# A change to a kernel

A Trainium2 kernel in Tile. Each change is traced through the code before it is run; then its result is given, and at the end why.

## The inputs

From the reference program:

~~~python
D_MODEL = 1024
BATCH = 1
SEQ = 512
DEPTH = 2
N_MEM = 256
HEAD_DIM = 64
ROPE_THETA = 500000.0
ROPE_DIM = HEAD_DIM // 4
NORM_EPS = 1e-6
NEG_INF = -1e30
ATTN_Q_BLOCK = 128
A_HEADS = 6
MOBA_BLOCK = 256
MOBA_TOPK = 3
MOBA_Q_BLOCK = 64
B_HEADS = 6
B_LORA_W = 32
B_LORA_A = 32
RWKV_GN_EPS = 64e-5
C_HEADS = 4
C_VDIM = 2 * HEAD_DIM
D_HEADS = 4
D_CHUNK = 64
M_HEADS = 4
A_W = A_HEADS * HEAD_DIM
B_W = B_HEADS * HEAD_DIM
C_W = C_HEADS * C_VDIM
D_W = D_HEADS * HEAD_DIM
M_W = M_HEADS * HEAD_DIM
MIX_W_EVEN = A_W + B_W + M_W
MIX_W_ODD = C_W + D_W + M_W
B_SHIFT_W = 3 * B_W + B_LORA_W + B_LORA_A
EVEN_SIZES = (A_W, A_W, A_W, A_W, B_SHIFT_W, B_W, M_W, M_W)
ODD_SIZES = (2 * C_HEADS * HEAD_DIM, 2 * C_HEADS * HEAD_DIM, C_W, C_W, D_W, D_W, D_W, D_W, M_W, M_W)
EVEN_IN = sum(EVEN_SIZES)
ODD_IN = sum(ODD_SIZES)
N_EVEN = (DEPTH + 1) // 2
N_ODD = DEPTH // 2
kernel_name = 'hybrid_moba_rwkv7_diffattn_hgrn2'
F32 = jnp.float32
~~~

## The kernel

This version passes the check below. Parts that the changes do not touch are left out, as marked.

~~~python
import math
from contextlib import ExitStack, contextmanager
import numpy as np
import concourse.bass as bass
import concourse.tile as tile
from concourse import mybir
from concourse._compat import with_exitstack
F32 = mybir.dt.float32
F32R = mybir.dt.float32r
I32 = mybir.dt.int32
AF = mybir.ActivationFunctionType
OP = mybir.AluOpType
AX = mybir.AxisListType
PSUM = bass.MemoryType.PSUM
P = 128
D = 1024
S = 512
NM = 256
NT = S // P
KC = D // P
WCOL = 256
EPS = 1e-6
PE_ = 50
PW_ = 500000
PN_ = 600000
PD_ = 1000000
# ... lines 27 to 36 stand in the diff
LAM_INIT = 0.8 - 0.6 * math.exp(-0.3 * 1)
CDEC = math.exp(-0.5)
RSQ_MAGIC = float(0x5F3759DF - 2 ** 31)
RSQ_C = (0.433312995322703, -1.4448411359116249, 0.938308384716311)
EV = dict(qkv=0, ga=1152, r=1536, k=1920, v=2304, lora=2688, gb=2752, qm=3136, gm=3392)
OD = dict(qk=0, vc=1024, gc=1536, qd=2048, fd=2304, idd=2560, gd=2816, qm=3072, gm=3328)
PRM = {}
def _prm_layout():
    c = 0
    for name, n in (("ln0", 8), ("ln1", 8), ("mg0", 8), ("mg1", 8), ("mu", 9), ("mul", 1), ("w0", 3), ("a0", 3),
                    ("kk", 3), ("ka", 3), ("rk", 3), ("lng", 3), ("lnb", 3), ("sub", 1), ("dgn", 1),
                    ("mq0", 1), ("mq1", 1), ("mk0", 1), ("mk1", 1), ("aq", 1), ("ak", 1), ("cq", 1), ("ck", 1),
                    ("g16", 64), ("lam", 256)):
        PRM[name] = (c, n)
        c += n
    return c
NPRM = _prm_layout()
def pack_params(i):
    out = np.zeros((P, NPRM), np.float32)
    def put(name, a):
        c, n = PRM[name]
        a = np.asarray(a, np.float32)
        out[:a.shape[0], c:c + n] = a
# ... lines 60 to 71 left out
    for name, key in (("w0", "b_w0"), ("a0", "b_a0"), ("kk", "b_k_k"), ("ka", "b_k_a"), ("rk", "b_r_k"),
# ... lines 73 to 84 left out
def shape_consts():
    parts = []
    def add(name, a):
        a = np.asarray(a, np.float32)
        a = a.reshape(P, -1)
        CST[name] = (sum(p.shape[1] for p in parts), a.shape[1])
        parts.append(a)
    r = np.arange(P)
    add("ident", np.eye(P))
    pos = np.arange(S, dtype=np.float32)
# ... lines 95 to 102 left out
    sg = np.where(r < 64, -1.0, 1.0)[:, None]
    add("mr", (s64 <= t64) * sg)
    add("sg", sg)
    same = lambda m: s64 // m == t64 // m
    add("lu", np.stack([s64 <= t64, s64 >= t64, s64 < t64, s64 > t64], 1))
    add("lev", np.stack([same(2 * m) & ~same(m) for m in (1, 2, 4, 8, 16, 32)], 1))
    add("tri2", np.stack([same(m) & np.where((s64 // m) % 2 == 0, t64 <= s64, t64 >= s64)
                          for m in (2, 4, 8, 16, 32)], 1))
    add("i64", s64 == t64)
    s32, t32 = (r % 32)[:, None], np.arange(32)[None, :]
    lev = [(s32 // (2 * m) == t32 // (2 * m)) & (s32 % (2 * m) < m) & (t32 % (2 * m) >= m) for m in (1, 2, 4, 8, 16)]
    add("bo", (r[:, None] // 64 == r[None, :] // 64))
    add("bo2", (r[:, None] // 64 == np.arange(2)[None, :]))
    add("hlev", np.stack([lev[4], lev[3], lev[2], lev[1], s32 == t32, lev[0]], 1))
# ... lines 117 to 120 left out
def tile_trunk(ctx, tc, x_in, memT_in, w_mem, e_w_in, e_w_out, o_w_in, o_w_out, ln_g, w2_in, a2_in,
               prm_in, cst_in, out):
    nc = tc.nc
    V, A, G, T = nc.vector, nc.scalar, nc.gpsimd, nc.tensor
    cp = ctx.enter_context(tc.tile_pool(name="cp", bufs=1))
    wp = ctx.enter_context(tc.tile_pool(name="wp", bufs=2))
    sp = ctx.enter_context(tc.tile_pool(name="sp", bufs=2))
    ps = ctx.enter_context(tc.tile_pool(name="ps", bufs=2, space=PSUM))
    def tl(pool, shape, name, dt=F32, **kw):
        return pool.tile(shape, dt, tag=name, name=name, **kw)
    tn = [0]
    def pj(name="pj"):
        if name == "t":
            tn[0] ^= 1
            name = f"t{tn[0]}"
        return ps.tile([P, 512], F32, tag=name, name=name, bufs=2 if name == "pj" else 1)
    sps = [None]
    def s2(name="s"):
        return sps[0].tile([P, 2, 512], F32, tag=name, name=name)
# ... lines 140 to 151 left out
    def C(name, j=None):
        return cst[name] if j is None else cst[name][:, j:j + 1]
    def R(name, j=None):
        c, n = PRM[name]
        return prm[:, c:c + n] if j is None else prm[:, c + j:c + j + 1]
    tc.cur_priority = 0
    act_hi = tl(cp, [P, KC, S], "act_hi", F32R)
    act_lo = tl(cp, [P, KC, S], "act_lo", F32R)
# ... lines 160 to 162 left out
        V.tensor_tensor(t, r, r, op=OP.mult)
        V.scalar_tensor_tensor(t, t, RSQ_C[0], y, op0=OP.mult, op1=OP.mult)
        V.scalar_tensor_tensor(t, t, RSQ_C[1], t, op0=OP.add, op1=OP.mult)
        V.scalar_tensor_tensor(r, t, RSQ_C[2], r, op0=OP.add, op1=OP.mult)
        V.tensor_tensor(t, r, r, op=OP.mult)
        V.scalar_tensor_tensor(t, t, 4.0, y, op0=OP.mult, op1=OP.mult)
        V.scalar_tensor_tensor(r, t, -3.0, r, op0=OP.add, op1=OP.mult)
    def weights(segs, k0=0, nk=KC):
        n = sum(w for _, _, w in segs)
        hi = tl(wp, [P, KC, WCOL], "hi", F32R)
        lo = tl(wp, [P, KC, WCOL], "lo", F32R)
        for ka in range(k0, k0 + nk, 4):
# ... lines 175 to 201 left out
    def projN(hi, lo, c0, n, i, ah, al, done, ks=range(KC)):
# ... lines 203 to 216 left out
    def chunk(segs, body, k0=0, nk=KC, hot=False):
        if hot:
            hi, lo = weights(segs, k0, nk)
        else:
            with band("w"):
                hi, lo = weights(segs, k0, nk)
# ... lines 223 to 244 left out
    def mem_load(l, mp):
        memT = tl(mp, [P, KC, NM], "memT")
        src = memT_in.rearrange("(k p) t -> p k t", p=P)
# ... lines 248 to 257 left out
    def mem_first(mp):
        memT = tl(mp, [P, KC, NM], "memT")
        src = memT_in.rearrange("(k p) t -> p k t", p=P)
# ... lines 261 to 279 left out
    def mem_first_k(mp, memT, w):
        kn = tl(mp, [P, 2, NM], "kn")
        sq = tl(mp, [P, 2, NM], "ksq")
# ... lines 283 to 289 left out
    def mem_stat(mp, memT):
        sq = tl(mp, [P, NM], "msq")
        V.tensor_tensor(memT, memT, memT, op=OP.mult)
# ... lines 293 to 298 left out
        V.tensor_tensor(mss, mrs, mrs, op=OP.mult)
    def mem_k(l, mp, mh, ml):
        kn = tl(mp, [P, 2, NM], "kn")
        sq = tl(mp, [P, 2, NM], "ksq")
# ... lines 303 to 317 left out
    def mem_norm(l, kn, sq):
# ... lines 319 to 323 left out
        V.tensor_tensor(ss, ss, b(mss), op=OP.mult)
        V.tensor_scalar(ss, ss, 1.0 / 64, EPS, op0=OP.mult, op1=OP.add)
        rsqrt(f(ss), f(r), 8, "m")
        V.tensor_tensor(r, r, b(mrs), op=OP.mult)
        kv = kn.rearrange("p i (h d) -> p (i h) d", d=64)
# ... lines 329 to 336 left out
        A.activation(km, t, AF.Identity, scale=R(f"mk{l}"))
# ... lines 338 to 359 left out
        A.activation(th, o, AF.Tanh, scale=0.5)
        V.scalar_tensor_tensor(dst, th, 1.0, o, op0=OP.add, op1=OP.mult)
# ... lines 362 to 378 left out
        A.activation(dst[0], t, AF.Identity, scale=gcol)
        V.scalar_tensor_tensor(dst[1], t, gcol, dst[0].bitcast(F32), op0=OP.mult, op1=OP.subtract)
# ... lines 381 to 392 left out
    def softmax_unit(ap, qT, kT, i):
# ... lines 394 to 397 left out
        rs = tl(sp, [P, 2], "rs")
# ... lines 399 to 406 left out
        V.scalar_tensor_tensor(sg, o, half, sg, op0=OP.mult, op1=OP.mult)
    evac_n = dict.fromkeys(EVP, 0)
    def evac(dst, src, kind="d"):
        evac_n[kind] += 1
        if EVP[kind][evac_n[kind] % len(EVP[kind])] == "A":
            A.activation(dst, src, AF.Copy)
        else:
            V.tensor_copy(dst, src)
    def attn_causal_pair(ap, qT, kT, v, v0, q, sg):
        PT = [tl(ap, [P, 13, P], "PT") for _ in range(2)]
        st = {}
        def scores(i):
            pr, rs = softmax_unit(ap, qT[q % 2], kT[q % 2], i)
# ... lines 420 to 444 left out
    def attn_mem_pair(ap, l, qmT, kmT, q, sg):
        PT = [tl(ap, [P, 10 if l else 13, P], "PT") for _ in range(2)]
        st = {}
        def scores(i0):
            s = s2()
            sv = s.rearrange("p a (i m) -> p a i m", m=NM)
# ... lines 451 to 454 left out
            rs = tl(sp, [P, 4], "mrs4")
# ... lines 456 to 490 left out
    def out_proj(w, x, k0, nk, last=False):
        for c in range(4):
            def body(hi, lo, c=c):
                for i in range(NT):
                    def done(o, i=i):
                        cs = slice(256 * c, 256 * c + 256)
                        V.tensor_tensor(x[i][:, cs], o, x[i][:, cs], op=OP.add)
                        if last and c > 1:
                            cs = slice(0, 768) if c == 2 else cs
                            nc.sync.dma_start(oi[i][:, cs], x[i][:, cs])
                    projN(hi, lo, 0, 256, i, act_hi, act_lo, done, range(k0, k0 + nk))
            chunk([(w, 256 * c, 256)], body, k0, nk)
    def pipeline(units):
        due = {}
        n = 0
        while n < len(units) or due:
            if n < len(units):
                first, later = units[n]
# ... lines 509 to 514 left out
    def nat_chunk(w, wc, n, nat, c0, heads=(), hot=False):
        def body(hi, lo):
            sst = [tl(sp, [P, NT * nh], f"qss{nh}", bufs=3) for _, nh, _ in heads]
            for i in range(NT):
                def done(o, i=i):
                    evac(nat[:, i, c0:c0 + n], o)
                    if not heads:
                        return
                    sq = tl(sp, [P, 4, 64], "sq", bufs=1)
                    for (h0, nh, _), ss in zip(heads, sst):
                        for h in range(nh):
                            A.activation(sq[:, h0 + h], o[:, 64 * (h0 + h):64 * (h0 + h + 1)], AF.Square,
                                         accum_out=ss[:, i * nh + h:i * nh + h + 1])
                projN(hi, lo, 0, n, i, act_hi, act_lo, done)
            with band("n"):
                for (h0, nh, tab), ss in zip(heads, sst):
                    nat_norm(nat, c0 + 64 * h0, nh, tab, ss)
        chunk([(w, wc, n)], body, hot=hot)
    def gate_chunk(w, segs):
        def body(hi, lo):
            for z, (_, d) in enumerate(segs):
                projT(hi, lo, z * P, P, lambda o, d=d: gate(d, o))
# ... lines 537 to 539 left out
    def bcast_row(dst, src):
        nc.sync.dma_start(dst, bass.AP(tensor=src.tensor, offset=src.offset, ap=[[0, P], [1, D]]))
    def pool(ph, name, bufs=1, **kw):
        return ph.enter_context(tc.tile_pool(name=name, bufs=bufs, reuse_waits="tile", **kw))
    ew, ow = e_w_in, o_w_in
    st0 = ExitStack()
    n0 = pool(st0, "n0")
    sg0 = [tl(n0, [P, S], f"sg{3 + j}") for j in range(3)]
# ... lines 548 to 553 left out
    def make_tabs(names):
        for n in names:
            j = ("aq", "ak", "cq", "ck").index(n)
            g16 = prm[:, PRM["g16"][0] + 16 * j:PRM["g16"][0] + 16 * j + 16]
            for c in ("cosx", "sinx"):
                tabs[n, c] = tb = tl(cp, [P, NT, 16], f"tab{n[1]}{c}")
                G.tensor_tensor(tb, C(c).rearrange("p (i d) -> p i d", d=16),
                                g16[:, None, :].to_broadcast([P, NT, 16]), op=OP.mult)
    with ExitStack() as ph:
# ... lines 563 to 572 left out
        for h in range(2):
            t = pj("t")
            T.matmul(t, one_row, grow[:, 512 * h:512 * h + 512], start=True, stop=True)
            A.activation(gb[:, 512 * h:512 * h + 512], t, AF.Copy)
        A.activation(mss[:, 0:1], ones, AF.Tanh)
        memT, msq, wm = mem_first(mp)
        kn, sq = mem_first_k(mp, memT, wm[0])
        nc.sync.dma_start(xt[0], xi[0])
        nc.sync.dma_start(xt[1], xi[1])
        load_cst(cp, "ident", "rope")
        ident = C("ident")
# ... lines 584 to 598 left out
        for m in range(2):
            V.tensor_tensor(lscr, lamv[:, 2 * m], lamv[:, 2 * m + 1], op=OP.mult)
            V.tensor_reduce(lam2[:, m:m + 1], lscr, axis=AX.X, op=OP.add)
        A.activation(lam2, lam2, AF.Exp)
        V.tensor_tensor(nlam, lam2[:, 1:2], lam2[:, 0:1], op=OP.subtract)
        V.tensor_scalar(nlam, nlam, -LAM_INIT, None, op0=OP.add)
        with band("n"):
            mem_norm(0, kn, sq)
# ... lines 607 to 609 left out
    hw0 = col("hw0", 6)
    V.tensor_scalar(hw0, prm[:, PRM["w0"][0]:PRM["w0"][0] + 6], 0.5, None, op0=OP.mult)
    oka = col("oka", 3)
    V.tensor_scalar(oka, R("ka"), -0.5, 1.0, op0=OP.mult, op1=OP.add)
    hka = col("hka", 3)
    V.tensor_scalar(hka, R("ka"), 0.5, None, op0=OP.mult)
    ncd = col("ncd")
    V.memset(ncd, -0.5 * CDEC)
    gq = {}
    for n, sgn in (("aq", -0.125), ("ak", 1.0), ("cq", -0.125), ("ck", 1.0)):
        g = col("g" + n)
        tmp = col("t" + n)
        V.tensor_scalar(tmp, C("rope", 0), sgn, None, op0=OP.mult)
        V.tensor_scalar(g, C("rope", 1), R(n), sgn, op0=OP.mult, op1=OP.mult)
        V.tensor_tensor(g, g, tmp, op=OP.add)
        gq[n] = g
    for n in ("mq0", "mq1"):
        g = col("g" + n)
        V.tensor_scalar(g, R(n), -0.125, None, op0=OP.mult)
        gq[n] = g
    subg = col("sub")
# ... lines 631 to 820 stand in the diff
        V.tensor_scalar(vv, vv, 1.0 / 64, 64e-5, op0=OP.mult, op1=OP.add)
# ... lines 822 to 833 stand in the diff
        sg = [None] * 3 + sg0 + [None] * 2
        with ExitStack() as ph:
            rp = pool(ph, "rp")
            psum_pool(ph, "psr", 1)
            load_cst(rp, "mr", "bo2")
# ... lines 839 to 860 stand in the diff
                def body(hi, lo):
                    c0 = 0
                    for (n, q), (_, _, m) in zip(ch, segs):
                        def done(o, n=n, q=q, m=m):
                            if n == "l":
                                lr = tl(sp, [64, S], "th")
                                shift(o, lr, R("mul"), omu[:, 9:10], 64)
                                A.activation(lr[0:32], lr[0:32], AF.Tanh)
                                for m in range(2):
                                    z, y = (slice(32 * (m ^ j), 32 * (m ^ j) + 32) for j in range(2))
                                    A.activation(lor[z, m], lr[z], AF.Copy)
                                    V.tensor_tensor(lor[y, m], lr[z], lor[z, m].bitcast(F32), op=OP.subtract)
# ... lines 873 to 884 stand in the diff
                chunk(segs, body)
            def va45(o):
                vTs = tl(sp, [P, S], "th")
                A.activation(vTs, o, AF.Copy)
                t = pj()
                for i in range(NT):
                    T.transpose(t[:, i * P:(i + 1) * P], vTs[:, i * P:(i + 1) * P], ident)
                evac(nat0[:, :, 1024:1152], t.rearrange("p (i t) -> p i t", t=P))
# ... lines 893 to 903 stand in the diff
                r2=lambda: bs_chunk([("r", 2), ("k", 2)]), v2=lambda: bs_chunk([("v", 2)]),
                q1=lambda: qkv(1), q2=lambda: qkv(2), q3=lambda: qkv(3),
                g0=lambda: gate_chunk(ew, [(EV["gb"], sg[3]), (EV["gb"] + P, sg[4])]),
                g1=lambda: chunk([(ew, EV["gb"] + 256, P), (ew, EV["qkv"] + 1024, P)], gb2va),
                qm=lambda: nat_chunk(ew, EV["qm"], 256, qn0, 0, [(0, 4, None)]))
# ... lines 909 to 915 stand in the diff
        x1p = pool(ctx, "x1p", side="right")
        for i in range(NT):
            t = tl(x1p, [P, D], f"x1{i}")
            nc.sync.dma_start(t, xi[i])
            x1.append(t)
        with ExitStack() as ph:
            np_ = pool(ph, "np")
            psum_pool(ph, "psa", 2)
            ap = pool(ph, "ap", 4)
            qT = parts(np_, "qT")
            kT = parts(np_, "kT")
            qmT = parts(np_, "qmT")
            for j in (0, 1, 2, 6, 7):
                sg[j] = tl(np_, [P, S], f"sg{j}")
            gate_chunk(ew, [(EV["gm"], sg[6]), (EV["gm"] + P, sg[7])])
            gate_chunk(ew, [(EV["ga"], sg[0]), (EV["ga"] + P, sg[1])])
            gate_chunk(ew, [(EV["ga"] + 256, sg[2])])
            def load(q):
                def f():
                    nat_T(nat0, q * P, gq["aq"], qT[q % 2])
                    nat_T(nat0, 384 + q * P, gq["ak"], kT[q % 2])
# ... lines 937 to 941 left out
            us = attn_mem_pair(ap, 0, qmT, kmT, 0, sg[6]) + attn_mem_pair(ap, 0, qmT, kmT, 1, sg[7])
            us[PO0[0]][1].append((PO0[1], load(1)))
            for q in range(3):
                us += attn_causal_pair(ap, qT, kT, nat0, 768, q, sg[q])
            def first_part():
                for k in range(3, KC):
                    split_act(k, sg[k])
# ... lines 949 to 952 left out
            for k in range(3):
                split_act(k, sg[k])
        st0.close()
    even_layer()
    with ExitStack() as ph:
# ... lines 958 to 970 left out
        kn, sq = mem1()
        with band("n"):
            mem_norm(1, kn, sq)
        mem_T(1, kn)
    def hgrn_pair(dp, q, qx, fd, idn, sgd, rm128):
        qd = qx[:, 0]
        f3 = lambda t: t.rearrange("p (c t) -> p c t", t=P)
        e = tl(dp, [P, S], "he")
        lf = tl(dp, [P, S], "hlf")
        V.tensor_scalar(lf, fd, 0.0, None, op0=OP.min)
        A.activation(e, fd, AF.Abs)
        A.activation(e, e, AF.Exp, scale=-1.0)
        A.activation(e, e, AF.Ln, bias=ones)
        V.tensor_tensor(lf, lf, e, op=OP.subtract)
        k = tl(dp, [P, S], "hk")
        V.tensor_tensor(k, lf, fd, op=OP.subtract)
        A.activation(k, k, AF.Exp)
        b = tl(dp, [P, S], "hb")
        V.tensor_tensor_scan(b, rm128, lf, 0.0, op0=OP.mult, op1=OP.add)
        hs = [slice(0, 64), slice(64, 128)]
        q4 = [slice(32 * j, 32 * j + 32) for j in range(4)]
        at = [tl(dp, [P, NT, P], f"hat{p}", bufs=1) for p in range(2)]
        for p in range(2):
            G.memset(at[p], 0.0)
        tmp = [tl(dp, [P, 6, NT, 32], f"htm{p}", bufs=1) for p in range(2)]
        hl = C("hlev").rearrange("p (l t) -> p l t", t=32)
        def level(hh):
            x = tl(dp, [P, S], "hx", bufs=3)
            bv = b.rearrange("p (c z h) -> p c z h", z=2, h=hh)
            xv = x.rearrange("p (c z h) -> p c z h", z=2, h=hh)
            nb = S // (2 * hh)
            ref = bv[:, :, 0, hh - 1:hh].to_broadcast([P, nb, hh])
            V.tensor_tensor(xv[:, :, 1, :], bv[:, :, 1, :], ref, op=OP.subtract)
            V.tensor_tensor(xv[:, :, 0, :], ref, bv[:, :, 0, :], op=OP.subtract)
            A.activation(x, x, AF.Exp)
            qv = qd.rearrange("p (c z h) -> p c z h", z=2, h=hh)
            kv = k.rearrange("p (c z h) -> p c z h", z=2, h=hh)
            V.tensor_tensor(xv[:, :, 1, :], xv[:, :, 1, :], qv[:, :, 1, :], op=OP.mult)
            V.tensor_tensor(xv[:, :, 0, :], xv[:, :, 0, :], kv[:, :, 0, :], op=OP.mult)
            return x
        def lev64():
            x = level(64)
            s = s2()
            for p in range(2):
                for i in range(NT):
                    T.matmul(s[0:64, p, i * 64:i * 64 + 64], x[hs[p], i * P:i * P + 64],
                             x[hs[p], i * P + 64:(i + 1) * P], start=True, stop=True)
            for p in range(2):
                A.activation(at[p][0:64, :, 64:128], s[0:64, p, 0:256].rearrange("p (i t) -> p i t", t=64), AF.Copy)
        def lev32():
            x = level(32)
            s = s2()
            for p in range(2):
                for i in range(NT):
                    for m in range(2):
                        o = i * P + 64 * m
                        T.matmul(s[q4[2 * m], p, i * 32:i * 32 + 32], x[hs[p], o:o + 32], x[hs[p], o + 32:o + 64],
                                 start=True, stop=True)
            for p in range(2):
                for m in range(2):
                    A.activation(at[p][q4[2 * m], :, 64 * m + 32:64 * m + 64],
                                 s[q4[2 * m], p, 0:128].rearrange("p (i t) -> p i t", t=32), AF.Copy)
        blocks = [(p, i, j, slice(i * P + 32 * j, i * P + 32 * j + 32))
                  for p in range(2) for i in range(NT) for j in range(4)]
        def masked(s, g0):
            for p in range(2):
                V.tensor_tensor(tmp[p][:, g0:g0 + 2], s[:, p, 0:2 * P].rearrange("p (l i t) -> p l i t", l=2, t=32),
                                hl[:, g0:g0 + 2, None, :].to_broadcast([P, 2, NT, 32]), op=OP.mult)
        def small(g0):
            s = s2()
            for l in range(2):
                x = level(16 >> (g0 + l))
                for p, i, j, o in blocks:
                    c = l * P + i * 32
                    T.matmul(s[q4[j], p, c:c + 32], x[hs[p], o], x[hs[p], o], start=True, stop=True)
            masked(s, g0)
        def last():
            s = s2()
            A.activation(qx[:, 1], lf, AF.Exp)
            V.tensor_tensor(qx[:, 1], qx[:, 1], qd, op=OP.mult)
            sv = s[:, :, 0:2 * P].rearrange("p a (l t) -> p a l t", t=P)
            for p, i, j, o in blocks:
                T.matmul(sv[q4[j], p, :, i * 32:i * 32 + 32], k[hs[p], o], qx[hs[p], :, o], start=True, stop=True)
# ... lines 1054 to 1065 left out
        V.tensor_tensor(e, e, k, op=OP.mult)
# ... lines 1067 to 1074 left out
        V.tensor_tensor(qh, qd, eb, op=OP.mult)
# ... lines 1076 to 1080 left out
        st = tl(dp, [P, 3, 64], "hst")
# ... lines 1082 to 1095 left out
        sq = tl(dp, [P, 8, 64], "hsq")
# ... lines 1097 to 1100 left out
        V.tensor_reduce(ss, sq, axis=AX.X, op=OP.add)
# ... lines 1102 to 1106 left out
        V.scalar_tensor_tensor(sgd, t, dgnh, sgd, op0=OP.mult, op1=OP.mult)
    def attn_diff_head(ap, qT, kT, v, h, sg):
        PT = tl(ap, [P, 10, P], "PT")
        st = {}
        def scores(i):
            n = (i + 1) * P
            pr, rs = softmax_unit(ap, qT[h % 2], kT[h % 2], i)
# ... lines 1114 to 1129 left out
        def final():
# ... lines 1131 to 1137 left out
            sq = tl(ap, [P, NT, P], "Osq", bufs=1)
# ... lines 1139 to 1157 left out
    def odd_layer():
        st1 = ExitStack()
        n1 = pool(st1, "n1")
        sg = [tl(n1, [P, S], f"sg{j}") for j in range(8)]
# ... lines 1162 to 1164 left out
        with ExitStack() as ph2:
# ... lines 1166 to 1185 left out
            todo = dict(
# ... lines 1187 to 1189 left out
                qm=lambda: nat_chunk(ow, OD["qm"], 256, qn, 0, [(0, 4, None)]),
# ... lines 1191 to 1204 left out
                def f():
                    nat_T(nat, h * P, gq["cq"], qT[h % 2])
                    nat_T(nat, 512 + h * P, gq["ck"], kT[h % 2])
# ... lines 1208 to 1253 left out
~~~

## The check

Each version is built for the chip and then run in the instruction-level simulator with its race detector on. The run must end, and the outputs must be finite and agree with the reference within bounds. A version can fail by a data race, a semaphore race, a deadlock, NaN or inf, wrong values, a read of memory that it has not written, or a refusal by the build. The simulator fills memory that was never written with NaN and refuses most reads of bytes that still belong to an earlier tile. Tile gives a tile its slot at its first write; tiles of one tag take their slots in the order in which the code first writes them, while other ready work may be reordered; a deadlock over slots is found when the kernel is built.

## Change 1, to the kernel above

~~~diff
--- before.py
+++ after.py
@@ -27,10 +27,10 @@
 AD = 1
 ADM = 3
 HGO = '2AB40'
-EVP = {'d': 'VA', 't': 'AV', 'c': 'AV', 'h': 'AVV'}
+EVP = {'d': 'VA', 't': 'AV', 'c': 'A', 'h': 'AVV'}
 PO0 = (1, 1, 5, 2, 5)
 PO1 = (1, 2, 5, 2, 8, 1, 11, 4, 4)
-RWO = 'l0 k0 qm r1 v1 q1 r2 g0 v2 q2 q3 g1'
+RWO = 'l0 k0 r1 v1 r2 v2 qm q1 g0 q2 q3 g1'
 ODO = 'fd id qd g0 c3 c2 c4 c1 qm c0 c5 gd gm g2'
 NG0 = ((0, 1), (2,), (3,))
 NG1 = ((0,), (1, 2), (3,))
@@ -631,190 +631,224 @@
     V.tensor_scalar(subg, R("sub"), 0.5 * (1.0 - LAM_INIT), None, op0=OP.mult)
     dgnh = col("dgn")
     V.tensor_scalar(dgnh, R("dgn"), 0.5, None, op0=OP.mult)
-    def rwkv_prep(rp, q, rkv, lor, rm64, w2a):
-        r, kv = rkv
-        k, v = kv[:, :, 0, :], kv[:, :, 1, :]
+    hs = [slice(0, 64), slice(64, 128)]
+    def rwkv_tiles(rp):
+        return dict(nr=tl(rp, [P, 4, S], "nr3"), pl=tl(rp, [P, 3, 8], "pl3"), bon=tl(rp, [P, 3, S], "bon3"),
+                    nb=tl(rp, [P, 3, NT, 64], "nb3"), NN=tl(rp, [P, 3, 2, NT, P], "NN3"),
+                    BA=tl(rp, [P, 3, 2, NT, P], "BA3"), Z=tl(rp, [P, 3, 7, 64], "Z3"),
+                    Yv=tl(rp, [P, 3, 2, NT, 64], "Yv3"))
+    def rwkv_prep(pp, X, q, rkv, lor, rm64, w2a):
+        r, k, v = rkv
         t8 = lambda t: t.rearrange("p (c t) -> p c t", t=64)
-        bkT = tl(rp, [P, 8, 2, 64], "bkT")
-        a, e2 = bkT[:, :, 0, :], bkT[:, :, 1, :]
-        L = tl(rp, [P, S], "lw")
+        i2 = lambda t: t.rearrange("p (i a t) -> p a i t", a=2, t=64)
+        p2 = lambda t: t.rearrange("p (a i t) -> p a i t", a=2, t=64)
+        lu = C("lu").rearrange("p (l t) -> p l t", t=64)
+        lub = lambda l: lu[:, l, None, None, :].to_broadcast([P, 2, NT, 64])
+        rows = [(i, h, p) for i in range(NT) for p in range(2) for h in range(2)]
+        nr = X["nr"]
+        n, rs = nr[:, 0], nr[:, q + 1]
+        BA, NN = X["BA"][:, q], X["NN"][:, q]
+        bkT = tl(pp, [P, 2, S], "bkT")
+        b, e2 = bkT[:, 0], bkT[:, 1]
+        L = tl(pp, [P, S], "lw")
         for m in range(2):
-            z = pj("t0")
+            z = pj("t")
             T.matmul(z, w2a[:, m, q * P:(q + 1) * P], lor[:, m, :], start=True, stop=True)
-            A.activation(a if m else L, t8(z) if m else z, AF.Tanh, scale=0.5, bias=hw0[:, 3 * m + q:3 * m + q + 1])
+            A.activation(b if m else L, z, AF.Tanh, scale=0.5, bias=hw0[:, 3 * m + q:3 * m + q + 1])
         A.activation(L, L, AF.Identity, scale=-0.5 * CDEC, bias=ncd)
         V.tensor_tensor_scan(L, rm64, L, 0.0, op0=OP.mult, op1=OP.add)
-        e1 = tl(rp, [P, 8, 65], "e1")
+        e1 = tl(pp, [P, 8, 65], "e1")
         V.memset(e1[:, :, 0:1], 1.0)
         A.activation(e1[:, :, 1:65], t8(L), AF.Exp)
-        A.activation(e2, t8(L), AF.Exp, scale=-1.0)
-        kk2 = tl(rp, [P, S], "t1")
-        A.activation(t8(kk2), k, AF.Square, scale=R("kk", q))
-        sst = pj("t0")
+        A.activation(e2, L, AF.Exp, scale=-1.0)
+        kk2 = tl(pp, [P, S], "t1", bufs=4)
+        A.activation(kk2, k, AF.Square, scale=R("kk", q))
+        sst = pj("t")
         for i in range(NT):
             T.matmul(sst[:, 2 * i:2 * i + 2], kk2[:, i * P:(i + 1) * P], C("bo2"), start=True, stop=True)
         y = tl(sp, [P, 8], "ky")
         V.tensor_scalar(y, sst[:, :8], 1e-24, None, op0=OP.max)
         rn = tl(sp, [P, 8], "krn")
         rsqrt(y, rn, 8)
-        rnx = tl(rp, [P, 8, 64], "t1")
+        rnx = tl(pp, [P, 8, 64], "t1", bufs=4)
         A.activation(rnx, rn[:, :, None].to_broadcast([P, 8, 64]), AF.Copy)
-        rnb = pj("t0")
+        rnb = pj("t")
         for i in range(NT):
             T.transpose(rnb[:, i * P:(i + 1) * P], rnx[:, 2 * i:2 * i + 2].rearrange("p a b -> p (a b)"), ident)
-        kk = tl(rp, [P, 8, 64], "kk")
-        V.scalar_tensor_tensor(kk, k, R("kk", q), t8(rnb), op0=OP.mult, op1=OP.mult)
-        q1 = tl(rp, [P, 8, 64], "t1")
-        A.activation(q1, a, AF.Identity, scale=hka[:, q:q + 1], bias=oka[:, q:q + 1])
+        kk = tl(pp, [P, S], "lw")
+        V.scalar_tensor_tensor(kk, k, R("kk", q), rnb, op0=OP.mult, op1=OP.mult)
+        q1 = tl(pp, [P, S], "t1", bufs=4)
+        A.activation(q1, b, AF.Identity, scale=hka[:, q:q + 1], bias=oka[:, q:q + 1])
         V.tensor_tensor(k, k, q1, op=OP.mult)
-        nr = tl(rp, [P, 2, S], "nr", bufs=2)
-        V.tensor_tensor(t8(nr[:, 0]), kk, e1[:, :, 0:64], op=OP.mult)
-        V.tensor_tensor(t8(nr[:, 1]), r, e1[:, :, 1:65], op=OP.mult)
-        plc = tl(rp, [P, 8], "plc", bufs=2)
-        V.tensor_copy(plc, e1[:, :, 64])
-        V.scalar_tensor_tensor(a, a, 1.0, kk, op0=OP.add, op1=OP.mult)
-        V.scalar_tensor_tensor(a, a, 0.5, e2, op0=OP.mult, op1=OP.mult)
+        V.tensor_tensor(t8(n), t8(kk), e1[:, :, 0:64], op=OP.mult)
+        V.tensor_tensor(t8(rs), t8(r), e1[:, :, 1:65], op=OP.mult)
+        V.tensor_copy(X["pl"][:, q], e1[:, :, 64])
+        V.scalar_tensor_tensor(b, b, 1.0, kk, op0=OP.add, op1=OP.mult)
+        V.scalar_tensor_tensor(b, b, 0.5, e2, op0=OP.mult, op1=OP.mult)
         V.tensor_tensor(e2, k, e2, op=OP.mult)
-        t1 = tl(rp, [P, 8, 64], "t1")
+        t1 = tl(pp, [P, S], "t1", bufs=4)
         V.scalar_tensor_tensor(t1, r, R("rk", q), k, op0=OP.mult, op1=OP.mult)
-        bs = pj("t0")
-        T.matmul(bs, C("bo"), t1.rearrange("p c t -> p (c t)"), start=True, stop=True)
-        bon = tl(rp, [P, S], "bon", bufs=2)
-        V.tensor_tensor(t8(bon), t8(bs), v, op=OP.mult)
-        hs = [slice(0, 64), slice(64, 128)]
-        s = s2()
-        for p in range(2):
-            for c in range(8):
-                o = s[hs[c % 2], p, (c // 2) * 64:(c // 2) * 64 + 64]
-                b_, n_ = bkT[hs[p], c, 0, :], nr[hs[p], 0, c * 64:(c + 1) * 64]
-                T.matmul(o, n_ if p else b_, b_ if p else n_, start=True, stop=True)
-        lu = C("lu").rearrange("p (l t) -> p l t", t=64)
-        nb = tl(rp, [P, NT, 64], "nb", bufs=2)
-        nb2 = tl(rp, [P, NT, 64], "t1")
-        sv = s[:, :, 0:256].rearrange("p a (i t) -> p a i t", t=64)
+        bs = pj("t")
+        T.matmul(bs, C("bo"), t1, start=True, stop=True)
+        V.tensor_tensor(X["bon"][:, q], bs, v, op=OP.mult)
+        vt = tl(pp, [P, NT, P], "lw")
+        t = pj("t")
+        for i in range(NT):
+            T.transpose(t[:, i * P:(i + 1) * P], v[:, i * P:(i + 1) * P], ident)
+        A.activation(vt.rearrange("p i t -> p (i t)"), t, AF.Copy)
+        cz = lambda i, h: slice((2 * i + h) * 64, (2 * i + h) * 64 + 64)
+        s = s2("s")
+        sv = s.rearrange("p a (i t) -> p a i t", t=P)
+        for i, h, p in rows:
+            nc_ = cz(i, h)
+            if p:
+                T.matmul(sv[hs[h], p, i, 0:64], n[hs[p], nc_], b[hs[p], nc_], start=True, stop=True)
+                T.matmul(sv[hs[h], p, i, 64:P], b[hs[p], nc_], rs[hs[p], nc_], start=True, stop=True)
+            else:
+                T.matmul(sv[hs[h], p, i], b[hs[p], nc_], nr[hs[p], 0:q + 2:q + 1, nc_], start=True, stop=True)
+        nb = X["nb"][:, q]
+        nb2 = tl(pp, [P, NT, 64], "t1", bufs=4)
         for p, d in enumerate((nb, nb2)):
-            V.tensor_tensor(d, sv[:, p], lu[:, 2 + p, None, :].to_broadcast([P, NT, 64]), op=OP.mult)
+            V.tensor_tensor(d, sv[:, p, :, 0:64], lu[:, 2 + p, None, :].to_broadcast([P, NT, 64]), op=OP.mult)
         V.tensor_tensor(nb, nb, nb2, op=OP.add)
-        nk = tl(rp, [P, 2, 8, 64], "nk")
-        ar = tl(rp, [P, 2, 8, 64], "ar", bufs=2)
-        for z in range(2):
-            s = s2()
-            sv = s.rearrange("p a (c x t) -> p a c x t", x=2, t=64)
-            zs = slice(4 * z, 4 * z + 4)
-            for c in range(4):
-                for p in range(2):
-                    T.matmul(sv[:, p, c], bkT[hs[p], 4 * z + c].rearrange("p a t -> p (a t)"),
-                             nr[hs[p], :, (4 * z + c) * 64:(4 * z + c + 1) * 64], start=True, stop=True)
-            V.tensor_tensor(nk[hs[1], :, zs], sv[hs[1], :, :, 0, :],
-                            lu[hs[1], 2, None, None, :].to_broadcast([64, 2, 4, 64]), op=OP.mult)
-            V.tensor_tensor(ar[:, :, zs], sv[:, :, :, 1, :], C("mr")[:, None, None, :].to_broadcast([P, 2, 4, 64]),
-                            op=OP.mult)
-        V.tensor_tensor(bkT, bkT, plc[:, :, None, None].to_broadcast([P, 8, 2, 64]), op=OP.mult)
-        uv = tl(rp, [P, 2, 8, 64], "uv", bufs=2)
-        s = s2()
-        sv = s.rearrange("p z (c t) -> p (z c) t", t=P)
-        for c in range(8):
-            T.transpose(sv[:, c], kv[:, c].rearrange("p a t -> p (a t)"), ident)
-        for p in range(2):
-            A.activation(uv[hs[1], p], sv[hs[1], :, hs[p]], AF.Copy)
-        bk = tl(rp, [P, 8, P], "bk", bufs=2)
-        s = s2()
-        sv = s.rearrange("p z (c t) -> p (z c) t", t=P)
-        for c in range(8):
-            T.transpose(sv[:, c], bkT[:, c].rearrange("p a t -> p (a t)"), ident)
-        A.activation(bk.rearrange("p c t -> p (c t)"), s.rearrange("p z t -> p (z t)"), AF.Copy, scale=C("sg"))
-        t = pj("t0")
-        for p in range(2):
-            for c in range(8):
-                m = 4 * p + c // 2
-                T.matmul(t[hs[c % 2], m * 64:m * 64 + 64], nk[hs[1], p, c, :], uv[hs[1], p, c, :],
+        V.tensor_tensor(BA[:, :, :, 64:P], sv[:, :, :, 64:P], lub(0), op=OP.mult)
+        s = s2("c")
+        sv = s.rearrange("p a (i t) -> p a i t", t=P)
+        for i, h, p in rows:
+            T.matmul(sv[hs[h], p, i], e2[hs[p], cz(i, h)], nr[hs[p], 0:q + 2:q + 1, cz(i, h)], start=True, stop=True)
+        nk = tl(pp, [P, 2, NT, 64], "t1", bufs=4)
+        V.tensor_tensor(nk, sv[:, :, :, 0:64], lub(2), op=OP.mult)
+        av = tl(pp, [P, 2, NT, 64], "t1", bufs=4)
+        V.tensor_tensor(av, sv[:, :, :, 64:P], lub(0), op=OP.mult)
+        b8 = bkT.rearrange("p a (c t) -> p a c t", t=64)
+        V.tensor_tensor(b8, b8, X["pl"][:, q, None, :, None].to_broadcast([P, 2, 8, 64]), op=OP.mult)
+        kt = tl(pp, [P, NT, P], "t1", bufs=4)
+        for f, dst in ((n, NN[:, :, :, 64:P]), (b, BA[:, :, :, 0:64]), (e2, None)):
+            t = pj("t")
+            for i in range(NT):
+                T.transpose(t[:, i * P:(i + 1) * P], f[:, i * P:(i + 1) * P], ident)
+            if dst is None:
+                A.activation(kt.rearrange("p i t -> p (i t)"), t, AF.Copy)
+            else:
+                A.activation(dst, i2(t), AF.Copy)
+        ph_ = lambda t, p, i: t[:, (p * NT + i) * 64:(p * NT + i) * 64 + 64]
+        for src, dst in ((nk, NN[:, :, :, 0:64]), (av, X["Yv"][:, q])):
+            t = pj("t")
+            for i, h, p in rows:
+                T.matmul(ph_(t, p, i)[hs[h]], src[hs[h], p, i], vt[hs[h], i, hs[p]], start=True, stop=True)
+            A.activation(dst, p2(t), AF.Copy)
+        t = pj("t")
+        for i, h, p in rows:
+            c = 2 * i + h
+            if c < 7:
+                T.matmul(t[hs[p], c * 64:c * 64 + 64], kt[hs[h], i, hs[p]], vt[hs[h], i, hs[p]],
                          start=True, stop=True)
-        nv = tl(rp, [P, 8, 64], "nv", bufs=2)
-        A.activation(nv.rearrange("p m t -> p (m t)"), t, AF.Copy)
-        return dict(bon=bon, nr=nr, pl=plc, nb=nb, nv=nv, ar=ar, uv=uv, bk=bk)
-    def rwkv_inverse(rp, st):
-        E = st["nb"]
-        hs = [slice(0, 64), slice(64, 128)]
-        f = lambda t: t.rearrange("p i t -> p (i t)")
-        f3 = lambda t: t.rearrange("p (i t) -> p i t", t=64)
-        cm = lambda n, l: C(n).rearrange("p (l t) -> p l t", t=64)[:, l, None, :].to_broadcast([P, NT, 64])
-        xx = tl(rp, [P, NT, 64], "xx", bufs=2)
-        F = tl(rp, [P, NT, 64], "F", bufs=2)
-        V.tensor_tensor(xx, E, cm("lev", 0), op=OP.mult)
+        A.activation(X["Z"][:, q].rearrange("p c t -> p (c t)"), t[:, 0:448], AF.Copy)
+    def rwkv_inverse(ip, X):
+        J = 3 * NT // 2
+        E = X["nb"].rearrange("p q i t -> p (q i) t")
+        f = lambda t: t.rearrange("p b j t -> p (b j t)")
+        at = lambda t, h, j: t[h, j // J, j % J]
+        cm = lambda n, l: C(n).rearrange("p (l t) -> p l t", t=64)[:, l, None, None, :].to_broadcast([P, 2, J, 64])
+        E4 = E.rearrange("p (b j) t -> p b j t", b=2)
+        T4 = lambda n: tl(ip, [P, 2, J, 64], n)
+        xn_ = [0]
+        def x4():
+            xn_[0] ^= 1
+            return s2("sc"[xn_[0]])[:, :, 0:64 * J].rearrange("p b (j t) -> p b j t", t=64)
+        xx, F, R1, R2 = (T4(n) for n in ("xx", "F", "R1", "R2"))
+        V.tensor_tensor(xx, E4, cm("lev", 0), op=OP.mult)
         V.tensor_tensor(F, cm("i64", 0), xx, op=OP.subtract)
         for l in range(1, 6):
-            R1 = tl(rp, [P, NT, 64], "R1")
-            R2 = tl(rp, [P, NT, 64], "R2")
             V.transpose(f(R1), f(F))
             V.tensor_tensor(R1, R1, cm("tri2", l - 1), op=OP.mult)
-            x = pj("t1")
-            for i in range(NT):
+            x = x4()
+            for j in range(2 * J):
                 for h in hs:
-                    T.matmul(x[h, i * 64:i * 64 + 64], E[h, i, :], R1[h, i, :], start=True, stop=True)
+                    T.matmul(at(x, h, j), E[h, j], at(R1, h, j), start=True, stop=True)
             V.tensor_tensor(R2, F, cm("tri2", l - 1), op=OP.mult)
-            xx = tl(rp, [P, NT, 64], "xx", bufs=2)
-            V.tensor_tensor(xx, f3(x[:, :256]), cm("lev", l), op=OP.mult)
-            x = pj("t1")
-            for i in range(NT):
+            V.tensor_tensor(xx, x, cm("lev", l), op=OP.mult)
+            x = x4()
+            for j in range(2 * J):
                 for h in hs:
-                    T.matmul(x[h, i * 64:i * 64 + 64], xx[h, i, :], R2[h, i, :], start=True, stop=True)
-            F2 = tl(rp, [P, NT, 64], "F", bufs=2)
-            V.tensor_tensor(f(F2), f(F), x[:, :256], op=OP.subtract)
-            F = F2
-        g64 = tl(rp, [P, 8, 64], "g64")
-        lo = tl(rp, [P, NT, 64], "xx", bufs=2)
-        V.tensor_tensor(lo, F, cm("lu", 1), op=OP.mult)
-        x = pj("t1")
-        for i in range(NT):
+                    T.matmul(at(x, h, j), at(xx, h, j), at(R2, h, j), start=True, stop=True)
+            V.tensor_tensor(F, F, x, op=OP.subtract)
+        g = tl(ip, [P, 2, J, 2, 64], "g64")
+        V.tensor_tensor(xx, F, cm("lu", 1), op=OP.mult)
+        x = x4()
+        for j in range(2 * J):
             for h in hs:
-                T.matmul(x[h, i * 64:i * 64 + 64], lo[h, i, :], ident[h, h], start=True, stop=True)
-        V.tensor_tensor(g64[:, 0:4], F, cm("lu", 0), op=OP.mult)
-        A.activation(g64[:, 4:8], f3(x[:, :256]), AF.Copy)
-        st["g64"] = g64
-    def rwkv_chain(rp, st):
-        hs = [slice(0, 64), slice(64, 128)]
-        uv, bk, nr, pl, g64 = st["uv"], st["bk"], st["nr"], st["pl"], st["g64"]
-        nv = st["nv"].rearrange("p (a i) t -> p a i t", a=2)
-        Z = tl(rp, [P, 8, 64], "Z")
-        st["Z"] = Z
-        cs_ = st["c"] = s2("c")
-        V.memset(Z[:, 0, :], 0.0)
-        for c in range(8):
-            i, h = c // 2, c % 2
-            cs = slice(c * 64, c * 64 + 64)
+                T.matmul(at(x, h, j), at(xx, h, j), ident[h, h], start=True, stop=True)
+        V.tensor_tensor(g[:, :, :, 0], F, cm("lu", 0), op=OP.mult)
+        for z in range(2):
+            A.activation(g[:, z, :, 1], x[:, z], AF.Copy)
+        return g.rearrange("p b j a t -> p (b j) a t")
+    def rwkv_affine(ip, X, g):
+        AT = tl(ip, [P, 3, 8, 64], "AT3")
+        V.tensor_tensor(AT.rearrange("p q c t -> p (q c) t"),
+                        C("i64")[:, None, :].to_broadcast([P, 24, 64]),
+                        X["pl"].rearrange("p q c -> p (q c)")[:, :, None].to_broadcast([P, 24, 64]), op=OP.mult)
+        c4 = lambda t: t.rearrange("p (b c) t -> p b c t", b=2)
+        rows = [(i, h, p) for i in range(NT) for p in range(2) for h in range(2)]
+        for q in range(3):
+            NN, BA = X["NN"][:, q], X["BA"][:, q]
+            s = s2("s")
+            for i, h, p in rows:
+                T.matmul(s[hs[h], p, i * P:(i + 1) * P], g[hs[h], q * NT + i, p], NN[hs[h], p, i],
+                         start=True, stop=True)
+            for p in range(2):
+                o = s[:, p].rearrange("p (i t) -> p i t", t=P)
+                if p:
+                    V.tensor_scalar(NN[:, p], o, -1.0, None, op0=OP.mult)
+                else:
+                    A.activation(NN[:, p], o, AF.Copy, scale=-1.0)
+        for q in range(3):
+            NN, BA = X["NN"][:, q], X["BA"][:, q]
+            s = s2("c")
+            t = pj("t")
+            for i, h, p in rows:
+                c = 2 * i + h
+                T.matmul(s[hs[p], c // 4, (c % 4) * P:(c % 4 + 1) * P], NN[hs[h], p, i, 64:P], BA[hs[h], p, i],
+                         start=True, stop=True)
+                if c < 7:
+                    T.matmul(t[hs[p], c * 64:c * 64 + 64], BA[hs[h], p, i, 0:64], NN[hs[h], p, i, 0:64],
+                             start=True, stop=True)
+            sv = s.rearrange("p b (c t) -> p b c t", t=P)
+            d = c4(AT[:, q])
+            V.tensor_tensor(d, sv[:, :, :, 0:64], d, op=OP.add)
+            zf = X["Z"][:, q].rearrange("p c t -> p (c t)")
+            V.tensor_tensor(zf, t[:, 0:448], zf, op=OP.add)
+            d = X["nr"][:, q + 1].rearrange("p (b c t) -> p b c t", b=2, t=64)
+            V.tensor_tensor(d, sv[:, :, :, 64:P], d, op=OP.add)
+        return AT
+    def rwkv_chain(X, AT):
+        Z = X["Z"]
+        s = s2("s")
+        for c in range(1, 7):
+            o = s[:, c % 2, 0:192].rearrange("p (q t) -> p q t", t=64)
+            for q in range(3):
+                for h in hs:
+                    T.matmul(o[h, q], AT[h, q, c], Z[h, q, c - 1], start=True, stop=True)
+            V.tensor_tensor(Z[:, :, c], o, Z[:, :, c], op=OP.add)
+    def rwkv_out(ip, X, q, sgb):
+        y = pj("t").rearrange("p (a i t) -> p a i t", a=2, t=64)
+        NN, BA = X["NN"][:, q], X["BA"][:, q]
+        rows = [(i, h, p) for i in range(NT) for p in range(2) for h in range(2)]
+        for i, h, p in rows:
+            T.matmul(y[hs[h], p, i], BA[hs[h], p, i, 64:P], NN[hs[h], p, i, 0:64], start=i + p == 0,
+                     stop=i + h == 0, skip_group_check=True)
+        for i, h, p in rows:
+            c = 2 * i + h
             if c:
-                for p in range(2):
-                    T.matmul(cs_[hs[h], p, 0:64], nr[hs[p], 0, cs], Z[hs[p], c, :], start=True, stop=True)
-                W = tl(rp, [P, 2, 64], "W")
-                V.tensor_tensor(W[hs[h]], cs_[hs[h], :, 0:64], nv[hs[h], :, i, :], op=OP.add)
-            b = cs_[:, 0, 64:192]
-            for p in range(2):
-                T.matmul(b[hs[0], 64 * p:64 * p + 64], g64[hs[h], 4 * p + i, :], (W[hs[h], p] if c else nv[hs[h], p, i, :]),
-                         start=True, stop=True)
-            evac(uv[hs[0], :, c, :], b[hs[0], 0:P].rearrange("p (a t) -> p a t", a=2), "c")
-            if c == 7:
-                break
-            b = cs_[:, 1, 64:128]
-            for p in range(2):
-                T.matmul(b[hs[p]], bk[:, c, hs[p]], uv[:, p, c, :], start=True, stop=True)
-            V.scalar_tensor_tensor(Z[:, c + 1, :], Z[:, c, :], pl[:, c:c + 1], b, op0=OP.mult, op1=OP.add)
-    def rwkv_out(rp, st, q, sgb):
-        hs = [slice(0, 64), slice(64, 128)]
-        y = st["c"][:, :, 256:512]
-        units = [(c, p, y[hs[c % 2], p, (c // 2) * 64:(c // 2) * 64 + 64]) for c in range(8) for p in range(2)]
-        for c, p, o in units:
-            T.matmul(o, st["nr"][hs[p], 1, c * 64:(c + 1) * 64], st["Z"][hs[p], c, :], start=c < 2, stop=False,
-                     skip_group_check=True)
-        for c, p, o in units:
-            T.matmul(o, st["ar"][:, p, c, :], st["uv"][:, p, c, :], start=False, stop=True, skip_group_check=True)
-        Y = tl(rp, [P, 8, 64], "Y")
-        A.activation(Y.rearrange("p (i a) t -> p a i t", a=2), y.rearrange("p a (i t) -> p a i t", t=64),
-                     AF.Copy)
+                T.matmul(y[hs[h], p, i], X["nr"][hs[p], q + 1, c * 64:(c + 1) * 64], X["Z"][hs[p], q, c - 1],
+                         start=False, stop=True, skip_group_check=True)
+        Y = tl(ip, [P, 8, 64], "Y")
+        V.tensor_tensor(Y.rearrange("p (i a) t -> p a i t", a=2), y, X["Yv"][:, q], op=OP.add)
         mu = tl(sp, [P, 8], "ymu")
         V.tensor_reduce(mu, Y, axis=AX.X, op=OP.add)
         V.tensor_scalar(mu, mu, 1.0 / 64, None, op0=OP.mult)
         V.tensor_tensor(Y, Y, mu[:, :, None].to_broadcast([P, 8, 64]), op=OP.subtract)
-        sq = tl(rp, [P, 8, 64], "Yq")
+        sq = tl(ip, [P, 8, 64], "Yq")
         A.activation(sq, Y, AF.Square)
         vv = tl(sp, [P, 8], "yvv")
         V.tensor_reduce(vv, sq, axis=AX.X, op=OP.add)
@@ -822,12 +856,12 @@
         r = tl(sp, [P, 8], "yr")
         rsqrt(vv, r, 8, "y")
         V.tensor_tensor(Y, Y, r[:, :, None].to_broadcast([P, 8, 64]), op=OP.mult)
-        t = st["c"][:, 0, :]
+        t = pj("t")
         for i in range(NT):
             T.transpose(t[:, i * P:(i + 1) * P], Y[:, 2 * i:2 * i + 2].rearrange("p a t -> p (a t)"), ident)
-        yy = tl(rp, [P, S], "Yq")
+        yy = tl(ip, [P, S], "Yq")
         A.activation(yy, t, AF.Identity, scale=R("lng", q), bias=R("lnb", q))
-        V.tensor_tensor(yy, yy, st["bon"], op=OP.add)
+        V.tensor_tensor(yy, yy, X["bon"][:, q], op=OP.add)
         V.scalar_tensor_tensor(sgb, yy, 0.5, sgb, op0=OP.mult, op1=OP.mult)
     x1, mask = [], []
     def even_layer():
@@ -839,22 +873,22 @@
             rm64 = tl(cp, [P, S], "mask")
             G.memset(rm64, 1.0)
             G.memset(rm64.rearrange("p (c t) -> p c t", t=64)[:, :, 0:1], 0.0)
-            w2r = tl(rp, [96, 2, 384], "bkT")
+            X = rwkv_tiles(rp)
+            pps = ExitStack()
+            pp = pool(pps, "pp")
+            w2r = tl(pp, [96, 2, 384], "bkT")
             for j in range(3):
                 for m, src in enumerate((w2_in, a2_in)):
                     nc.sync.dma_start(w2r[32 * j:32 * j + 32, m], src)
-            w2a = tl(rp, [96, 2, 384], "w2a", F32R)
+            w2a = tl(pp, [96, 2, 384], "w2a", F32R)
             A.activation(w2a, w2r, AF.Copy)
             V.tensor_tensor(w2a[64:96], w2r[64:96], w2a[64:96].bitcast(F32), op=OP.subtract)
-            lor = tl(rp, [96, 2, S], "lor", F32R)
+            lor = tl(pp, [96, 2, S], "lor", F32R)
             def shift(o, dst, mu, om, m):
                 u = tl(sp, [P, S + 1], "th")
                 V.memset(u[:m, 0:1], 0.0)
                 A.activation(u[:m, 1:S + 1], o, AF.Identity, scale=mu[:m])
-                u = u[:m, 0:S]
-                if m == P:
-                    o, u = (t.rearrange("p (c t) -> p c t", t=64) for t in (o, u))
-                V.scalar_tensor_tensor(dst, o, om[:m], u, op0=OP.mult, op1=OP.add)
+                V.scalar_tensor_tensor(dst, o, om[:m], u[:m, 0:S], op0=OP.mult, op1=OP.add)
             got = {}
             def bs_chunk(ch):
                 segs = [(ew, EV["lora"], 64) if n == "l" else (ew, EV[n] + q * P, P) for n, q in ch]
@@ -873,12 +907,7 @@
                                     A.activation(lor[64:96, m], lr[z], AF.Copy)
                             else:
                                 j = "rkv".index(n) * 3 + q
-                                if n == "r":
-                                    got["r", q] = d = tl(rp, [P, 8, 64], n)
-                                else:
-                                    if n == "k":
-                                        got["kv", q] = tl(rp, [P, 8, 2, 64], "kv")
-                                    d = got["kv", q][:, :, "kv".index(n), :]
+                                got[n, q] = d = tl(pp, [P, S], n, bufs=1 if n == "v" else 2)
                                 shift(o, d, R("mu", j), omu[:, j:j + 1], P)
                         projT(hi, lo, c0, m, done)
                         c0 += m
@@ -893,11 +922,6 @@
             def gb2va(hi, lo):
                 projT(hi, lo, 0, P, lambda o: gate(sg[5], o))
                 projT(hi, lo, P, P, va45)
-            def pair(q):
-                st = rwkv_prep(rp, q, (got["r", q], got["kv", q]), lor, rm64, w2a)
-                rwkv_inverse(rp, st)
-                rwkv_chain(rp, st)
-                rwkv_out(rp, st, q, sg[3 + q])
             todo = dict(
                 l0=lambda: bs_chunk([("l", 0), ("r", 0)]), k0=lambda: bs_chunk([("k", 0), ("v", 0)]),
                 r1=lambda: bs_chunk([("r", 1), ("k", 1)]), v1=lambda: bs_chunk([("v", 1)]),
@@ -909,7 +933,14 @@
             for n in RWO.split():
                 todo[n]()
             for q in range(3):
-                pair(q)
+                rwkv_prep(pp, X, q, [got[n, q] for n in "rkv"], lor, rm64, w2a)
+            pps.close()
+            with ExitStack() as ips:
+                ip = pool(ips, "ip")
+                AT = rwkv_affine(ip, X, rwkv_inverse(ip, X))
+                rwkv_chain(X, AT)
+                for q in range(3):
+                    rwkv_out(ip, X, q, sg[3 + q])
         mask.append(tl(cp, [P, 512], "mask"))
         G.memset(mask[0][:, 0:384], 0.0)
         nc.sync.dma_start(mask[0][:, 384:512], cst_in[:, CST["tri"][0]:sum(CST["tri"])])
~~~

### Trace

1. Hunks.
- Constants: `EVP['c']` becomes 'A'; `RWO` puts r1, v1, r2, v2 before qm.
- `rwkv_tiles`: persistent tiles nr3, pl3, bon3, nb3, NN3, BA3, Z3, Yv3 in `rp`.
- `rwkv_prep`: temporaries in pool `pp` (bkT, lw, e1 with 1 buffer, t1 with 4); PSUM through `pj("t")`, `s2("s")`, `s2("c")`.
- `rwkv_inverse`: batched over 12 blocks in pool `ip`; `x4` alternates tags c and s.
- `rwkv_affine`, `rwkv_chain`: new matmuls into s, c, t0/t1.
- `rwkv_out`: `y` becomes one bank from `pj("t")`, with new start flags.
- `even_layer`: w2r, w2a, lor, r, k, v move to `pp`; r and k have 2 buffers, v has 1; three preps, then `pps.close()`.

2. Tag lw, one slot: L, then kk, then vt. L is last read by `A.activation(e2, L, ...)`, which does not need kk. kk is last read by `scalar_tensor_tensor(b, b, 1.0, kk, ...)`, ahead of vt's write and independent of it. bkT follows w2r, whose readers build w2a first. No cycle on these tags.

3. Tag t1, four slots, eight tiles per q: kk2, rnx, q1, t1, nb2, nk, av, kt. nb2 takes kk2's slot, nk rnx's, av q1's, kt t1's. Each earlier tile is dead after one early reader. Next q: kk2 waits on nb2, rnx on nk, whose readers need only vt of the earlier q. That closes.

4. Tags r, k, v. Order of first writes: r0, k0, v0, r1, k1, v1, r2, k2, v2. v1 needs v0's slot, released by the `bon` product and the transposes of prep(0). The chunk v1 holds a `pj` tile meanwhile. Does prep(0) need it? It uses only t0/t1, s, c, `sp` tags ky, krn and the rsqrt scratch. One shared tag matters: "th" (2 buffers) in `shift`. u of v1 holds one th slot until v1 is written; u of r2 holds the other until r2 gets r0's slot. prep(0) takes no th tile, and lr, written in l0, came earlier. `nat_chunk` as printed uses `projN`, not "t"; `projT` and `nat_norm` are left out. On the printed lines prep(0) can run, so the slots free up.

5. PSUM total: pj 2 banks, t0, t1, s 2, c 2, that is 8 of 8, the same tags as before the change. SBUF per partition, apart from the constants tile in rp: rp: nr 8 KiB, bon 6, nb 3, NN 12, BA 12, Z 5.25, Yv 6, about 52.5. pp: bkT 4, w2a 3, lor 4, lw 2, e1 2, t1 8, r 4, k 4, v 2, about 33. Sum about 86 KiB. The old rp, also without its constants tile, summed to about 85 (bkT 4, lw 2, e1 2, t1 2, kk 2, nr 8, bon 4, nb 2, nk 4, ar 8, uv 8, bk 8, nv 4, inverse 8, Z 2, W 0.5, Y and Yq 4, w2a 3, lor 4, r 2, kv 4). Growth is small. ip holds 6 + 6 + 6 + 4 = 22 KiB after pp closes.

6. Written before read. `nr[hs[p], 0:q + 2:q + 1, nc_]` selects rows 0 and q+1, both written in this prep. In the first `s2("s")`, p=0 writes 128 columns per i, p=1 writes 0:64 and 64:128; all read bytes are covered. NN 64:P and 0:64, BA 0:64 and 64:P are each written. Z reads `t[:, 0:448]`, chunks 0 to 6 for both p. In affine, s is written for c = 0..7 on both halves. `x4` uses 384 columns per bank, j = 0..11 covering both. Nothing unwritten is read.

7. Row tiles and banks. The Trainium skill, PSUM — Partial Sum Buffer, states that different row tiles cannot access the same PSUM bank at the same time and software must synchronise them; the measured error is for one bank × quadrant, while different quadrants of one bank run clean for other pairings. Tile gives two TensorE instructions queue order only. The row tile follows the start partition of the inputs. New matmul groups:
- prep scores: inputs `hs[p]`, bank p. One row tile per bank.
- `ph_(t, p, i)[hs[h]]` with inputs `hs[h]`: one bank, row tile h writes only partitions hs[h], the diagonal form; no quadrant sees two row tiles.
- affine first loop, chain, inverse: input half equals output half. Diagonal too.

8. The Z product in prep: `T.matmul(t[hs[p], c * 64:...], kt[hs[h], i, hs[p]], vt[hs[h], i, hs[p]])`. Trips: (i,h,p) = (0,0,0): rows 0-63, output partitions 0-63, columns 0:64. Next (0,1,0): rows 64-127, output partitions 0-63, columns 64:128 of the same bank t. (0,0,1) and (0,1,1) repeat this on partitions 64-127. Middle, i=2: c=4 and 5, both in that bank. Last, i=3: only h=0. So two back-to-back matmuls from different row tiles write the same bank and the same quadrants. Is anything between them? Both read kt and vt, already complete; neither reads the other's result. The Trainium skill, TensorE: Matmul & The Clock Gate, states that matmuls in distinct row groups run concurrently, starting within about 4 ns. Start and end in program order does not keep their writes apart. The removed code kept output bank p with row tile p for such cases. This is an unordered PSUM bank conflict in prep(0).

9. The same form recurs. In affine, `s[hs[p], c // 4, ...]` with inputs `hs[h]`: c=0 and c=1 fall in bank 0, partitions hs[0], row tiles 0 and 64. `t[hs[p], c * 64:...]` likewise. In `rwkv_out`, second loop: inputs `hs[p]`, output `y[hs[h], p, i]`, one bank; (0,1,0) then (0,1,1) are adjacent once c=0 is skipped, both onto partitions 64-127 from different row tiles.

10. Start flags in `rwkv_out`: `start=i + p == 0` holds for (0,0,0) and (0,1,0), the first write on each partition half. Later columns are disjoint, find clear bits and overwrite; the second loop accumulates on set bits. c=0 rightly has no state term. The flags are sound.

11. Values. BA = [b·pl transposed, masked b·r], NN becomes −G·[nk·v, n]. AT = diag(pl) + (−Gn)ᵀb, Z[c] = kᵀv + bᵀU plus ATᵀ Z[c−1], y = arᵀU + (r + correction)ᵀ Z[c−1] + Yv. The old sign −1 on the b rows is now the scale −1.0. `g[hs[h], q*NT+i, p]` matches the old index 4p+i. The in-place `F` update reads F for R1 and R2 first. No error appears. Each VectorE operation takes at most one PSUM input, and SBUF inputs start on the same partition.

12. Weighing. Slots, space, initialisation, flags and algebra close. The fault left is step 8: cross-row-tile writes into one bank × quadrant with only queue order between them, met first in the Z product of prep(0), before those of step 9. Whether the builder refuses it at build time, the Trainium skill does not say; on the printed lines it is forecast to show as a PSUM bank conflict.

Verdict before the run: it fails with a data race (chance of passing: 27 in 100).

### Result

The version failed with a data race.

~~~text
PsumBankConflict: PSUM bank conflict (core 0): PE WRITE(t0_1961) and the earlier PE WRITE(t0_1961) both use PSUM bank 1, partitions 0-31, and nothing orders them: the earlier instruction is PE instruction #391 and engine PE is only synchronized with PE instructions through #374. PSUM collision: two Tensor Engine matmuls from different row tiles (stationary operands at SBUF partitions 0 and 64, tiling mode 64x64) write the same PSUM bank quadrant (partitions 0-63 and 0-63) without ordering. The PE array runs different row tiles of one tiling mode concurrently; on trn2 this is NRT error 1004 (PSUM_COLLISION) at 4 or more fp32 columns per matmul and silently wrong sums at 1-2 columns.
Prior Instruction I-1962 :  PE Matmult wait:S[Activation_49]>=93 out=[dt.float32@t0_1961_set:[[512, 64], [1, 64]]] in=[dt.float32@lw_1847_set:[[512, 64], [1, 64]], dt.float32@t1_1906_set:[[512, 64], [1, 64]]] start_tensor_calc=True stop_tensor_calc=True tile_size=(64, 64) tile_position=(0, 0) 
Current Instruction I-1963 :  PE Matmult out=[dt.float32@t0_1961_set+64:[[512, 64], [1, 64]]] in=[dt.float32@lw_1847_set+32768:[[512, 64], [1, 64]], dt.float32@t1_1906_set+32768:[[512, 64], [1, 64]]] start_tensor_calc=True stop_tensor_calc=True tile_size=(64, 64) tile_position=(64, 0) 
~~~

## Trying a fix

Step 8 found it. `t0_1961` is the tile of the Z product in `rwkv_prep`; I-1962 and I-1963 are its first two matmuls, inputs at partitions 0 and 64, both onto partitions 0-63 of bank 1. The repair tried here gives each row tile its own bank, there and at the places of step 9.

~~~diff
--- before.py
+++ after.py
@@ -738,11 +738,11 @@
                 T.matmul(ph_(t, p, i)[hs[h]], src[hs[h], p, i], vt[hs[h], i, hs[p]], start=True, stop=True)
             A.activation(dst, p2(t), AF.Copy)
-        t = pj("t")
+        s = s2("s")
         for i, h, p in rows:
-            c = 2 * i + h
-            if c < 7:
-                T.matmul(t[hs[p], c * 64:c * 64 + 64], kt[hs[h], i, hs[p]], vt[hs[h], i, hs[p]],
+            if 2 * i + h < 7:
+                T.matmul(s[hs[p], h, i * 64:i * 64 + 64], kt[hs[h], i, hs[p]], vt[hs[h], i, hs[p]],
                          start=True, stop=True)
-        A.activation(X["Z"][:, q].rearrange("p c t -> p (c t)"), t[:, 0:448], AF.Copy)
+        for h in range(2):
+            A.activation(X["Z"][:, q, h:7:2], s[:, h, 0:64 * (4 - h)].rearrange("p (i t) -> p i t", t=64), AF.Copy)
     def rwkv_inverse(ip, X):
         J = 3 * NT // 2
@@ -789,5 +789,5 @@
                         C("i64")[:, None, :].to_broadcast([P, 24, 64]),
                         X["pl"].rearrange("p q c -> p (q c)")[:, :, None].to_broadcast([P, 24, 64]), op=OP.mult)
-        c4 = lambda t: t.rearrange("p (b c) t -> p b c t", b=2)
+        c4 = lambda t: t.rearrange("p (c b) t -> p b c t", b=2)
         rows = [(i, h, p) for i in range(NT) for p in range(2) for h in range(2)]
         for q in range(3):
@@ -806,18 +806,18 @@
             NN, BA = X["NN"][:, q], X["BA"][:, q]
             s = s2("c")
-            t = pj("t")
+            tt = [pj("t") for _ in range(2)]
             for i, h, p in rows:
-                c = 2 * i + h
-                T.matmul(s[hs[p], c // 4, (c % 4) * P:(c % 4 + 1) * P], NN[hs[h], p, i, 64:P], BA[hs[h], p, i],
+                T.matmul(s[hs[p], h, i * P:(i + 1) * P], NN[hs[h], p, i, 64:P], BA[hs[h], p, i],
                          start=True, stop=True)
-                if c < 7:
-                    T.matmul(t[hs[p], c * 64:c * 64 + 64], BA[hs[h], p, i, 0:64], NN[hs[h], p, i, 0:64],
+                if 2 * i + h < 7:
+                    T.matmul(tt[h][hs[p], i * 64:i * 64 + 64], BA[hs[h], p, i, 0:64], NN[hs[h], p, i, 0:64],
                              start=True, stop=True)
             sv = s.rearrange("p b (c t) -> p b c t", t=P)
             d = c4(AT[:, q])
             V.tensor_tensor(d, sv[:, :, :, 0:64], d, op=OP.add)
-            zf = X["Z"][:, q].rearrange("p c t -> p (c t)")
-            V.tensor_tensor(zf, t[:, 0:448], zf, op=OP.add)
-            d = X["nr"][:, q + 1].rearrange("p (b c t) -> p b c t", b=2, t=64)
+            for h in range(2):
+                zf = X["Z"][:, q, h:7:2]
+                V.tensor_tensor(zf, tt[h][:, 0:64 * (4 - h)].rearrange("p (i t) -> p i t", t=64), zf, op=OP.add)
+            d = X["nr"][:, q + 1].rearrange("p (c b t) -> p b c t", b=2, t=64)
             V.tensor_tensor(d, sv[:, :, :, 64:P], d, op=OP.add)
         return AT
@@ -836,13 +836,16 @@
         rows = [(i, h, p) for i in range(NT) for p in range(2) for h in range(2)]
         for i, h, p in rows:
-            T.matmul(y[hs[h], p, i], BA[hs[h], p, i, 64:P], NN[hs[h], p, i, 0:64], start=i + p == 0,
-                     stop=i + h == 0, skip_group_check=True)
+            T.matmul(y[hs[h], p, i], BA[hs[h], p, i, 64:P], NN[hs[h], p, i, 0:64], start=True, stop=True)
+        yz = s2("s")[:, :, 0:256].rearrange("p a (i t) -> p a i t", t=64)
         for i, h, p in rows:
             c = 2 * i + h
             if c:
-                T.matmul(y[hs[h], p, i], X["nr"][hs[p], q + 1, c * 64:(c + 1) * 64], X["Z"][hs[p], q, c - 1],
-                         start=False, stop=True, skip_group_check=True)
+                T.matmul(yz[hs[h], p, i], X["nr"][hs[p], q + 1, c * 64:(c + 1) * 64], X["Z"][hs[p], q, c - 1],
+                         start=True, stop=True)
         Y = tl(ip, [P, 8, 64], "Y")
-        V.tensor_tensor(Y.rearrange("p (i a) t -> p a i t", a=2), y, X["Yv"][:, q], op=OP.add)
+        Yp = Y.rearrange("p (i a) t -> p a i t", a=2)
+        V.tensor_tensor(Yp, y, X["Yv"][:, q], op=OP.add)
+        V.tensor_tensor(Yp[:, :, 1:4], yz[:, :, 1:4], Yp[:, :, 1:4], op=OP.add)
+        V.tensor_tensor(Yp[hs[1], :, 0], yz[hs[1], :, 0], Yp[hs[1], :, 0], op=OP.add)
         mu = tl(sp, [P, 8], "ymu")
         V.tensor_reduce(mu, Y, axis=AX.X, op=OP.add)
~~~

Row tile h now writes bank h in both Z products and the AT product; in `rwkv_out` the state term uses bank p for row tile p, and the local term stays diagonal. PSUM stays at 8 banks. New risks are the even and odd chunk views (4 and 3 chunks of Z) and the unwritten chunk 0 of `yz`, which the split add skips. A numeric fault hidden so far remains possible, but the recounted layouts agree, so passing is likelier. Chance of passing: 79 in 100.

The patched version passed the check.

The pass shows that the conflict is gone from the Z product and that nothing else fails the check; the patched version was not run on a chip. The patch cures the fault, since the two row tiles no longer write the same bank and quadrant. Separate banks are one repair, not the only one: a wait that orders the two matmuls, or outputs in different quadrants, would also keep the rule. It gives up the PSUM accumulation in `rwkv_out`, at two more VectorE adds. The hunks in `rwkv_affine` and `rwkv_out` were not tested alone.

## Why change 1 failed

The rule comes from the message and from the Trainium skill, PSUM — Partial Sum Buffer, which agree: two matmuls from different row tiles of one tiling mode must not write one bank × quadrant without synchronisation. With 64 fp32 columns per matmul, above the threshold of 4, a chip would raise error 1004. Before the change, the scores gave bank p to row tile p, the nk·uv product read `hs[1]` alone, and the chain's alternating halves were ordered by the data that each chunk took from the one before.

The trace in hindsight. Step 8 decided it, naming the very pair of trips. One sum of step 5 is false: ip holds 28 KiB, not 22, because xx, F, R1 and R2 take 3 KiB each, 12 in all, beside g64 6, AT3 6, and Y and Yq 4. It decides nothing, since ip opens after pp closes and rp plus ip, about 80 KiB apart from the constants tile, stays below rp plus pp. The second faults of step 9 are all rewritten in the patched version; their own failure is not run. The result settles the doubt of step 12: the build accepted the kernel and the simulator caught the conflict. It also bears out the conclusions of steps 2 to 5, as no slot deadlock or space refusal came at build; step 4 rested on the left-out `projT` and `nat_norm`. The pass bears out the algebra of step 11, which the patch leaves as it was.

To carry over. When a change regroups matmuls that use only part of the array's rows into a shared PSUM bank, list for each matmul the input start partition, the output bank and the output partitions. Where two matmuls from different row tiles of one tiling mode write the same bank and share a 32-partition quadrant, and only queue order stands between them, they can collide even on disjoint columns.
